# A change to a kernel

A Trainium2 kernel in Tile for eight cores. Each change is traced through the code before it is run; then its result is given, and at the end why.

## The inputs

From the reference program:

~~~python
D_MODEL = 2048
BATCH = 1
SEQ = 512
DEPTH = 1
D_HGRN = D_MODEL // 2
HGRN_HEAD_DIM = 128
HGRN_HEADS = D_HGRN // HGRN_HEAD_DIM
D_CONV = D_MODEL - D_HGRN
D_MIX = D_HGRN + D_CONV
CONV_WIDTH = 3
CHUNK = 64
D_FF = -(-8 * D_MODEL // (3 * 256)) * 256
EPS = 1e-6
SPLIT_SIZES = (D_HGRN, D_HGRN, D_HGRN, D_HGRN, D_HGRN, D_CONV, D_CONV, D_CONV)
D_IN_PROJ = sum(SPLIT_SIZES)
SPLIT_OFFSETS = [int(o) for o in np.cumsum(SPLIT_SIZES)[:-1]]
kernel_name = "bidir_hgrn2_shortconv_hybrid"
_drawn_inputs = setup_float32
def setup_float32(seed: int = 0) -> dict:
    key = jax.random.key(0)
    ks = jax.random.split(key, 12)
    f32 = jnp.float32
    nrm = lambda k, shape, fan_in: jax.random.normal(k, shape, f32) * (fan_in ** -0.5)
    return {
        "x": jax.random.normal(ks[0], (BATCH, SEQ, D_MODEL), f32),
        "attn_norm_w": 1.0 + 0.02 * jax.random.normal(ks[1], (DEPTH, D_MODEL), f32),
        "w_in": nrm(ks[2], (DEPTH, D_MODEL, D_IN_PROJ), D_MODEL),
        "lb_fwd": 0.1 * jax.random.normal(ks[3], (DEPTH, D_HGRN), f32),
        "lb_bwd": 0.1 * jax.random.normal(ks[4], (DEPTH, D_HGRN), f32),
        "hgrn_norm_w": 1.0 + 0.02 * jax.random.normal(ks[5], (DEPTH, D_HGRN), f32),
        "conv_w": nrm(ks[6], (DEPTH, CONV_WIDTH, D_CONV), CONV_WIDTH),
        "w_out": nrm(ks[7], (DEPTH, D_MIX, D_MODEL), D_MIX),
        "ffn_norm_w": 1.0 + 0.02 * jax.random.normal(ks[8], (DEPTH, D_MODEL), f32),
        "w_gate_up": nrm(ks[9], (DEPTH, D_MODEL, 2 * D_FF), D_MODEL),
        "w_down": nrm(ks[10], (DEPTH, D_FF, D_MODEL), D_FF),
        "final_norm_w": 1.0 + 0.02 * jax.random.normal(ks[11], (D_MODEL,), f32),
    }
def setup_float32(seed=0):
    import zlib
    import numpy as np
    out = dict(_drawn_inputs(seed))
    spreads = {}
    factors = {'hgrn_norm_w': 7.588, 'ffn_norm_w': 4.744, 'final_norm_w': 2.903}
    for name, (base, spread) in spreads.items():
        noise = np.random.default_rng([zlib.crc32(name.encode()), seed]).standard_normal(out[name].shape)
        drawn = base * np.exp(spread * noise) if base else spread * noise
        out[name] = __import__('jax').numpy.asarray(drawn.astype(out[name].dtype))
    for name, factor in factors.items():
        out[name] = (out[name] * factor).astype(out[name].dtype)
    return out
def setup_inputs():
    return {k: jnp.asarray(v).astype(jnp.bfloat16) for k, v in setup_float32(0).items()}
~~~

## The kernel

This version passes the check below.

~~~python
import contextlib
import concourse.bass as bass
import concourse.tile as tile
from concourse import mybir
BF = mybir.dt.bfloat16
F32 = mybir.dt.float32
I32 = mybir.dt.int32
U8 = mybir.dt.uint8
G = [list(range(8))]
ACTF = mybir.ActivationFunctionType
ALU = mybir.AluOpType
ET = mybir.EngineType
EPS = 1e-6
AXES = ("core_a", "core_b", "hbm")
T = 512
D = 2048
KC = 16
FS = 704
def input_shard_spec():
    return {
        "hgrn_norm_w": (None, AXES),
        "conv_w": (None, None, AXES),
        "w_out": (None, None, AXES),
        "ffn_norm_w": (None, AXES),
        "final_norm_w": (AXES,),
    }
def view(t, off, dims):
    a = t[:]
    return bass.AP(a.tensor, a.offset + off, [a.ap[0], *dims])
def kernel(tc, ins, outs):
    nc = tc.nc
    x_d = ins["x"][0]
    out_d = outs[0][0]
    pid = nc.sync.partition_id()
    SYNC = mybir.DependencyInfo(mybir.DependencyClass.Sync, mybir.DependencyReason.DATA)
    def after(inst, earlier):
        tc.add_manual_dep(inst.ins, earlier.ins.name, SYNC, reason="DMA queue order")
    es = contextlib.ExitStack()
    with es:
        cst = es.enter_context(tc.sbuf_pool(name="cst", bufs=1))
        big = es.enter_context(tc.sbuf_pool(name="big", bufs=1))
        ps = es.enter_context(tc.psum_pool(name="ps", bufs=1))
        p1 = contextlib.ExitStack()
        rx1 = p1.enter_context(tc.sbuf_pool(name="rx1", bufs=1))
        hT = [rx1.tile([128, 8, 256], BF, name=f"hT{i}") for i in range(4)]
        rbx = rx1.tile([128, 8, 64], F32, name="rbx")
        mix_c = rx1.tile([128, 8, T], BF, name="mix_c")
        mix_r = rx1.tile([128, 8, T], BF, name="mix_r")
        xg = [big.tile([128, 2, 8, 256], BF, name=f"xg{j}") for j in range(2)]
        ssg = big.tile([128, 8, 4], F32, name="ssg")
        sem_of = {}
        cur = [None]
        cstack = [None]
        def open_collective(bufs):
            cstack[0] = contextlib.ExitStack()
            cur[0] = cstack[0].enter_context(tc.collective(
                replica_groups=G, shared_outs=[b for _, b in bufs], sems=len(bufs)))
            sem_of.update({key: (s, b) for (key, b), s in zip(bufs, cur[0].sems)})
        open_collective([*((f"h{i}", hT[i][:]) for i in range(4)), ("rb", rbx[:]), ("mc", mix_c[:]), ("mr", mix_r[:]), ("ss", ssg[:]),
                         *((f"x{j}{h}", xg[j][:, h, :, :]) for j in range(2) for h in range(2))])
        def gather(key, src):
            s, dst = sem_of[key]
            inc = cur[0].remote_dma_broadcast_einops(dst, src, remote_sem=s, repeat="R p t -> S p R t")
            cur[0].wait_inc(s, inc, acquire=[dst])
        es.enter_context(tc.manual_schedule(engines={ET.PE, ET.Pool, ET.SP, ET.DVE, ET.Activation}))
        w1 = p1.enter_context(tc.sbuf_pool(name="w1", bufs=1))
        wk = p1.enter_context(tc.sbuf_pool(name="wk1", bufs=2))
        mid = big
        x64 = w1.tile([128, 1024], BF, name="x64")
        nc.sync.dma_start(out=x64[:], in_=x_d[bass.ds(pid * 64, 64), :].rearrange("t (h c) -> h t c", h=2))
        vec = cst.tile([32, 128], BF, name="vec")
        nc.scalar.dma_start(out=vec[0:16, :], in_=ins["attn_norm_w"][0].rearrange("(k p) -> k p", p=128))
        nc.scalar.dma_start(out=vec[16:18, :], in_=ins["ffn_norm_w"][0].rearrange("(k p) -> k p", p=128))
        nc.scalar.dma_start(out=vec[18:19, :], in_=ins["hgrn_norm_w"][0:1, :])
        nc.scalar.dma_start(out=vec[19:22, :], in_=ins["conv_w"][0])
        wfin = cst.tile([128, 256], BF, name="wfin")
        nc.scalar.dma_start(out=wfin[:], in_=ins["final_norm_w"][:].unsqueeze(0).to_broadcast([128, 256]))
        w_in = ins["w_in"][0].rearrange("(h s q p) (j c) -> p h s q j c", p=128, s=2, q=4, j=8)
        order = [1, 2, 0, 3, 4, 6, 7, 5]
        wt = {j: big.tile([128, 2, 8, 128], BF, name=f"wt{j}", tag=f"wt{n}") for n, j in enumerate(order)}
        def load_w(j, piece):
            return [nc.sync.dma_start(out=wt[j][:, piece, h * 4:(h + 1) * 4, :],
                                      in_=w_in[:, h, piece, :, j, bass.ds(pid * 128, 128)]) for h in range(2)]
        load_w(1, 0)
        load_w(2, 0)
        it = cst.tile([128, 128], I32, name="it")
        nc.gpsimd.iota(it[:], pattern=[[1, 128]], base=0, channel_multiplier=0)
        ip = cst.tile([128, 128], I32, name="ip")
        nc.gpsimd.iota(ip[:], pattern=[[0, 128]], base=0, channel_multiplier=1)
        xr = cst.tile([128, 128], I32, name="xr")
        nc.vector.tensor_tensor(out=xr[:], in0=it[:], in1=ip[:], op=ALU.bitwise_xor)
        ident = cst.tile([128, 128], BF, name="ident")
        nc.vector.tensor_scalar(out=ident[:], in0=xr[:], scalar1=0, scalar2=None, op0=ALU.is_equal)
        fold = cst.tile([128, 64], F32, name="fold")
        nc.vector.tensor_tensor(out=fold[:], in0=ident[:, 0:64], in1=ident[:, 64:128], op=ALU.add)
        epsc = cst.tile([128, 1], F32, name="epsc")
        nc.gpsimd.memset(epsc[:], EPS)
        ones32 = cst.tile([128, 128], F32, name="ones32")
        nc.gpsimd.memset(ones32[:], 1.0)
        ones = cst.tile([128, 128], BF, name="ones")
        nc.gpsimd.memset(ones[:], 1.0)
        mhalf = cst.tile([128, 4], F32, name="mhalf")
        nc.gpsimd.memset(mhalf[:], -0.5)
        u = w1.tile([128, T + 2], BF, name="u")
        nc.gpsimd.memset(u[:, 0:1], 0.0)
        nc.gpsimd.memset(u[:, T + 1:T + 2], 0.0)
        warm = cst.tile([128, 1], F32, name="warm")
        nc.scalar.activation(warm[:], mhalf[:, 0:1], ACTF.Sigmoid)
        def rstd_of(wk, dst, ss, n, scale):
            p = dst.shape[0]
            t = wk.tile([128, n], F32, name="rs_t", tag=f"rs_t{n}")[0:p, :]
            nc.vector.tensor_scalar(out=t, in0=ss, scalar1=scale, scalar2=EPS, op0=ALU.mult, op1=ALU.add)
            nc.gpsimd.tensor_tensor(out=dst, in0=t, in1=mhalf[0:p, 0:n], op=ALU.pow)
        jk = w1.tile([128, 1024], BF, name="jk", tag="AT")
        ss1 = cst.tile([128, 1], F32, name="ss1")
        nc.scalar.activation(jk[:], x64[:], ACTF.Square, accum_out=ss1[:])
        vps = ps.tile([128, 32], BF, name="vps", tag="B", bufs=2)
        nc.tensor.transpose(vps[:, 0:32], vec[:], ident[0:32, 0:32])
        vcol = cst.tile([128, 32], F32, name="vcol")
        nc.vector.tensor_copy(vcol[:, 0:22], vps[:, 0:22])
        attn_w, ffn_w, hg_w, cw = vcol[:, 0:16], vcol[:, 16:18], vcol[:, 18:19], vcol[:, 19:22]
        tp = ps.tile([128, 8, 128], BF, name="tp", tag="B", bufs=2)
        for k in range(8):
            nc.tensor.transpose(tp[:, k, :], x64[:, k * 128:(k + 1) * 128], ident[:])
        def send_h(i):
            hs = w1.tile([128, 2, 2, 64], BF, name=f"hs{i}")
            ins_ = nc.vector.tensor_tensor(
                out=hs[:], in0=tp[:, i * 2:(i + 1) * 2, :].rearrange("p k (h t) -> p h k t", h=2),
                in1=attn_w.rearrange("p (h k) -> p h k", h=2)[:, :, i * 2:(i + 1) * 2].unsqueeze(3).to_broadcast([128, 2, 2, 64]),
                op=ALU.mult)
            gather(f"h{i}", hs[:].rearrange("p h k t -> p (h k t)"))
            return ins_
        hs0 = send_h(0)
        send_h(1)
        sst1 = ps.tile([64, 1], F32, name="sst1", tag="B", bufs=2)
        nc.tensor.matmul(sst1[:], lhsT=fold[:], rhs=ss1[:], start=True, stop=True)
        r1 = cst.tile([64, 1], F32, name="r1")
        rstd_of(wk, r1[:], sst1[:], 1, 1.0 / D)
        dg = w1.tile([64, 64], F32, name="dg")
        nc.vector.tensor_scalar(out=dg[:], in0=ident[0:64, 0:64], scalar1=r1[:], scalar2=None, op0=ALU.mult)
        send_h(2)
        last = send_h(3)
        ssb = ps.tile([128, 64], F32, name="ssb", tag="B", bufs=2)
        nc.tensor.matmul(ssb[:], lhsT=ones32[0:64, :], rhs=dg[:], start=True, stop=True)
        rb64 = w1.tile([128, 64], F32, name="rb64")
        nc.vector.tensor_copy(rb64[:], ssb[:])
        gather("rb", rb64[:])
        rb = rbx[:].rearrange("p r t -> p (r t)")
        after(load_w(1, 1)[0], hs0)
        load_w(2, 1)
        for j in order[2:]:
            f = load_w(j, 0)
            if j == order[2]:
                after(f[0], last)
            load_w(j, 1)
        xs = big.tile([128, 4, 256], BF, name="xs")
        nc.sync.dma_start(out=xs[:], in_=x_d.rearrange("(i p) d -> p i d", p=128)[:, :, bass.ds(pid * 256, 256)])
        wo = big.tile([128, KC, 256], BF, name="wo", tag="wo")
        nc.sync.dma_start(out=wo[:], in_=ins["w_out"][0].rearrange("(k p) d -> p k d", p=128))
        w_gu = ins["w_gate_up"][0].rearrange("(k p) (h f) -> p k h f", p=128, h=2)
        wgu0 = big.tile([128, KC, 2, 256], BF, name="wgu0")
        for k in range(0, KC, 4):
            for h in range(2):
                nc.sync.dma_start(out=wgu0[:, k:k + 4, h, :], in_=w_gu[:, k:k + 4, h, bass.ds(pid * FS, 256)])
        masks = {}
        for m in (1, 2, 4, 8, 16):
            masks[m] = cst.tile([128, 128], U8, name=f"mask{m}")
            nc.vector.tensor_scalar(out=masks[m][:], in0=xr[:], scalar1=m, scalar2=None, op0=ALU.is_ge)
        dcw = cst.tile([128, 3, 128], BF, name="dcw")
        for i in range(3):
            nc.vector.tensor_scalar(out=dcw[:, i, :], in0=ident[:], scalar1=cw[:, i:i + 1], scalar2=None, op0=ALU.mult)
        def acc_tile(name="acc"):
            return ps.tile([128, T], F32, name=name, tag="A", bufs=6)
        def proj_mm(acc, j, n):
            i, k = divmod(n, 4)
            nc.tensor.matmul(acc[:], lhsT=wt[j][:, i // 2, (k // 2) * 4 + (i % 2) * 2 + k % 2, :], rhs=hT[i][:, :, k * 64:(k + 1) * 64],
                             start=(n == 0), stop=(n == 15))
        F3 = w1.tile([128, 3 * T], F32, name="F3")
        Q2 = w1.tile([128, 2 * T], BF, name="Q2")
        K2 = w1.tile([128, 2 * T], BF, name="K2")
        kd = w1.tile([128, T], BF, name="kd")
        rb2q = w1.tile([128, T], F32, name="rbsq")
        nc.gpsimd.tensor_tensor(out=rb2q[:], in0=rb, in1=rb, op=ALU.mult)
        def scaled(acc, name, dt=F32, by=None):
            z = wk.tile([128, T], dt, name=name, tag="z" if dt == F32 else name)
            nc.vector.tensor_tensor(out=z[:], in0=acc[:], in1=rb if by is None else by, op=ALU.mult)
            return z
        a1, a2 = acc_tile(), acc_tile()
        for i in range(3):
            for a, j in ((a1, 1), (a2, 2)):
                for n in range(i * 4, i * 4 + 4):
                    proj_mm(a, j, n)
        for a, j in ((a1, 1), (a2, 2)):
            for n in range(12, 16):
                proj_mm(a, j, n)
        z = scaled(a1, "zf")
        nc.scalar.activation(F3[:, T:2 * T], z[:], ACTF.Sigmoid)
        nc.scalar.activation(K2[:, 0:T], z[:], ACTF.Sigmoid, scale=-1.0)
        z = scaled(a2, "zb")
        nc.scalar.activation(F3[:, 0:T], z[:], ACTF.Sigmoid)
        nc.scalar.activation(K2[:, T:2 * T], z[:], ACTF.Sigmoid, scale=-1.0)
        nc.scalar.activation(F3[:, 2 * T:3 * T], z[:], ACTF.Sigmoid)
        nc.scalar.activation(warm[:], mhalf[:, 0:1], ACTF.Silu)
        Ds = [F3]
        def next_d():
            n = T >> len(Ds)
            dn = w1.tile([128, 3 * n], F32, name=f"D{n}")
            nc.gpsimd.tensor_tensor(out=dn[:], in0=view(Ds[-1], 0, [[2, 3 * n]]), in1=view(Ds[-1], 1, [[2, 3 * n]]), op=ALU.mult)
            Ds.append(dn)
        for _ in range(4):
            next_d()
        nc.vector.tensor_tensor(out=kd[:], in0=K2[:, 0:T], in1=K2[:, T:2 * T], op=ALU.add)
        a = acc_tile()
        for n in range(16):
            proj_mm(a, 0, n)
        z = scaled(a, "zq")
        q = w1.tile([128, T], BF, name="q")
        nc.scalar.activation(q[:], z[:], ACTF.Silu)
        for h in range(2):
            nc.vector.tensor_tensor(out=Q2[:, h * T:(h + 1) * T], in0=q[:], in1=F3[:, h * T:(h + 1) * T], op=ALU.mult)
        st = {}
        def fill():
            for j, fin_ in ((3, fin_i), (4, fin_g), (6, fin_c), (7, fin_h), (5, fin_b)):
                acc = acc_tile()
                for n in range(16):
                    proj_mm(acc, j, n)
                    if n == 15:
                        fin_(acc)
                    if n == 5 and j == 4:
                        transpose_v()
                    if n == 5 and j == 5:
                        conv()
                    yield
        def fin_i(acc):
            vT = w1.tile([128, T], BF, name="vT")
            nc.vector.tensor_tensor(out=vT[:], in0=acc[:], in1=rb, op=ALU.mult)
            st["vT"] = vT
        v = w1.tile([128, 4, 128], BF, name="v")
        def transpose_v():
            vtp = ps.tile([128, 4, 128], BF, name="vtp", tag="B", bufs=2)
            for c in range(4):
                nc.tensor.transpose(vtp[:, c, :], st["vT"][:, c * 128:(c + 1) * 128], ident[:])
            nc.scalar.copy(v[:], vtp[:])
        def fin_c(acc):
            st["cg"] = scaled(acc, "zc", by=rb2q[:])
        def fin_h(acc):
            nc.vector.tensor_tensor(out=u[:, 1:T + 1], in0=acc[:], in1=st["cg"][:], op=ALU.mult)
        def conv():
            y = ps.tile([128, T], F32, name="yps", tag="B", bufs=2)
            for i in range(3):
                nc.tensor.matmul(y[:], lhsT=dcw[:, i, :], rhs=u[:, i:T + i], start=(i == 0), stop=(i == 2))
            st["y"] = scaled(y, "zy")
        def fin_b(acc):
            yconv = w1.tile([128, T], BF, name="yconv")
            st["yc"] = nc.vector.tensor_tensor(out=yconv[:], in0=acc[:], in1=st["y"][:], op=ALU.mult)
            gather("mc", yconv[:])
        def fin_g(acc):
            zg = scaled(acc, "zg")
            gw = w1.tile([128, T], BF, name="gw")
            nc.scalar.activation(gw[:], zg[:], ACTF.Silu)
            st["gw"] = gw
            nc.scalar.preload_act_table_set("natural_log_exp_and_others")
        filler = fill()
        def pump(n):
            for _ in range(n):
                next(filler, None)
        AT = w1.tile([128, 4 * T], BF, name="AT", tag="AT")
        at_diag = view(AT, 0, [[T + 128, 4], [1, 128]])
        def sc_tile(shape):
            return ps.tile(shape, F32, name="sc", tag="A", bufs=6)
        pump(6)
        sc = sc_tile([128, 4, 128])
        for c in range(4):
            nc.tensor.matmul(sc[:, c, :], lhsT=kd[:, c * 128:(c + 1) * 128], rhs=q[:, c * 128:(c + 1) * 128], start=True, stop=True)
        nc.scalar.copy(at_diag, sc[:])
        m, lvl = 1, 0
        while m < T:
            nb = T // (2 * m)
            pump(4 if m == 1 else 5)
            if m <= 64:
                sc = sc_tile([128, 4, 128])
                n1 = 128 // (2 * m)
                for c in range(4):
                    for h in range(2):
                        nc.tensor.matmul(view(sc, c * 128 + (1 - h) * m, [[2 * m, n1], [1, m]]),
                                         lhsT=K2[:, h * T + c * 128:h * T + (c + 1) * 128],
                                         rhs=view(Q2, (1 - h) * (T + m) + c * 128, [[2 * m, n1], [1, m]]), start=True, stop=True)
            elif m == 128:
                sc = sc_tile([128, 4, 128])
                for c in range(4):
                    h = c % 2
                    t_ = c ^ 1
                    nc.tensor.matmul(sc[:, c, :], lhsT=K2[:, h * T + c * 128:h * T + (c + 1) * 128],
                                     rhs=Q2[:, (1 - h) * T + t_ * 128:(1 - h) * T + (t_ + 1) * 128], start=True, stop=True)
            else:
                scs = []
                for g in range(2):
                    sc = sc_tile([128, 2, 256])
                    for e in range(2):
                        c = 2 * g + e
                        qo = (T + 256) if g == 0 else 0
                        nc.tensor.matmul(sc[:, e, :], lhsT=K2[:, g * T + c * 128:g * T + (c + 1) * 128], rhs=Q2[:, qo:qo + 256], start=True, stop=True)
                    scs.append(sc)
            if m < 256:
                dims = [[2 * m, nb], [T + m, 2], [1, m]]
                NB = T // m
                nc.vector.tensor_tensor(out=view(Q2, 0, dims), in0=view(Q2, 0, dims),
                                        in1=view(Ds[lvl], 1, [[2, nb], [NB - 1, 2], [0, m]]), op=ALU.mult)
                if m == 1:
                    for eng, h in ((nc.vector, 0), (nc.gpsimd, 1)):
                        d1 = view(K2, h * (T + m), [[2 * m, nb], [1, m]])
                        eng.tensor_tensor(out=d1, in0=d1, in1=view(Ds[0], NB + 1 + h * (NB - 1), [[2, nb], [0, m]]), op=ALU.mult)
                    for _ in range(3):
                        next_d()
                else:
                    nc.gpsimd.tensor_tensor(out=view(K2, 0, dims), in0=view(K2, 0, dims),
                                            in1=view(Ds[lvl], NB + 1, [[2, nb], [NB - 1, 2], [0, m]]), op=ALU.mult)
            if m <= 16:
                nc.vector.copy_predicated(at_diag, masks[m][:].unsqueeze(1).to_broadcast([128, 4, 128]), sc[:])
            elif m <= 64:
                for b in range(128 // m):
                    sb = (b ^ 1) * m
                    p = slice(b * m, (b + 1) * m)
                    nc.scalar.copy(view(AT, 0, [[T + 128, 4], [1, 128]])[p, :, sb:sb + m], sc[p, :, sb:sb + m])
            elif m == 128:
                nc.scalar.copy(view(AT, 128, [[2 * T + 256, 2], [T - 128, 2], [1, 128]]), sc[:].rearrange("p (i h) t -> p i h t", h=2))
            else:
                for g in range(2):
                    eng = nc.scalar.copy if g == 0 else nc.vector.tensor_copy
                    eng(view(AT, 2 * g * T + (1 - g) * 256, [[T, 2], [1, 256]]), scs[g][:])
            m *= 2
            lvl += 1
        pump(4)
        o = ps.tile([128, T], F32, name="o", tag="A", bufs=6)
        for c in range(4):
            nc.tensor.matmul(o[:], lhsT=v[:, c, :], rhs=AT[:, c * T:(c + 1) * T], start=(c == 0), stop=(c == 3))
        sq = w1.tile([128, T], BF, name="sq")
        nc.scalar.activation(sq[:], o[:], ACTF.Square)
        t1 = w1.tile([128, T], F32, name="t1")
        nc.vector.scalar_tensor_tensor(out=t1[:], in0=o[:], scalar=hg_w, in1=st["gw"][:], op0=ALU.mult, op1=ALU.mult)
        pump(4)
        ssh = ps.tile([128, T], F32, name="ssh", tag="B", bufs=2)
        nc.tensor.matmul(ssh[:], lhsT=ones[:], rhs=sq[:], start=True, stop=True)
        lr = w1.tile([128, T], F32, name="lr")
        nc.scalar.activation(lr[:], ssh[:], ACTF.Ln, bias=epsc[:], scale=1.0 / 128)
        nc.scalar.activation(lr[:], lr[:], ACTF.Exp, scale=-0.5)
        yrec = w1.tile([128, T], BF, name="yrec")
        yr = nc.vector.tensor_tensor(out=yrec[:], in0=lr[:], in1=t1[:], op=ALU.mult)
        gather("mr", yrec[:])
        pump(80)
        accs = [acc_tile("acc_o") for _ in range(2)]
        for j in range(2):
            cs = slice(j * 128, (j + 1) * 128)
            for k in range(8):
                nc.tensor.matmul(accs[j][:], lhsT=wo[:, k, cs], rhs=mix_r[:, k, :], start=(k == 0), stop=False)
            for i in range(4):
                nc.tensor.matmul(accs[j][:, i * 128:(i + 1) * 128], lhsT=xs[:, i, cs], rhs=ident[:], start=False, stop=False)
        x1h, x1l, sqs = [], [], []
        lastw = None
        for j in range(2):
            acc = accs[j]
            cs = slice(j * 128, (j + 1) * 128)
            for k in range(8):
                nc.tensor.matmul(acc[:], lhsT=wo[:, 8 + k, cs], rhs=mix_c[:, k, :], start=False, stop=(k == 7))
            for h in range(2):
                w = mid.tile([128, 256], BF, name=f"x1w{j}{h}")
                if j == 0:
                    lastw = nc.vector.tensor_scalar(out=w[:], in0=acc[:, h * 256:(h + 1) * 256], scalar1=ffn_w[:, j:j + 1], scalar2=None, op0=ALU.mult)
                else:
                    lastw = nc.scalar.activation(w[:], acc[:, h * 256:(h + 1) * 256], ACTF.Identity, scale=ffn_w[:, j:j + 1])
                gather(f"x{j}{h}", w[:])
        for j in range(2):
            acc = accs[j]
            s = mid.tile([128, T], BF, name=f"sq{j}")
            nc.scalar.activation(s[:], acc[:], ACTF.Square)
            sqs.append(s)
        for j in range(2):
            acc = accs[j]
            hi = mid.tile([128, T], BF, name=f"x1h{j}")
            nc.scalar.copy(hi[:], acc[:])
            lo = mid.tile([128, T], BF, name=f"x1l{j}")
            nc.vector.tensor_tensor(out=lo[:], in0=acc[:], in1=hi[:], op=ALU.subtract)
            x1h.append(hi)
            x1l.append(lo)
        nc.scalar.activation(warm[:], mhalf[:, 0:1], ACTF.Silu)
        p1.close()
        p2 = es.enter_context(contextlib.ExitStack())
        rx2 = p2.enter_context(tc.sbuf_pool(name="rx2", bufs=1, reuse_waits="tile"))
        w2 = p2.enter_context(tc.sbuf_pool(name="w2", bufs=1, reuse_waits="tile"))
        wk = p2.enter_context(tc.sbuf_pool(name="wk2", bufs=2, reuse_waits="tile"))
        wgu1 = [big.tile([128, KC, 448], BF, name=f"wgu1{h}") for h in range(2)]
        firsts = []
        for k in range(0, KC, 4):
            for h in range(2):
                firsts.append(nc.sync.dma_start(out=wgu1[h][:, k:k + 4, :], in_=w_gu[:, k:k + 4, h, bass.ds(pid * FS + 256, 448)]))
        after(firsts[3], yr)
        after(firsts[4], st["yc"])
        after(firsts[6], lastw)
        wgu = [[wgu0[:, :, 0, :], wgu0[:, :, 1, :]], [wgu1[0][:], wgu1[1][:]]]
        wtail = big.tile([128, KC, 2, 64], BF, name="wtail", tag="wt7")
        def up_mm(acc, lhs, j):
            for k in range(8):
                nc.tensor.matmul(acc[:], lhsT=lhs(2 * k + j), rhs=xg[j][:, :, k, :], start=(j == 0 and k == 0), stop=(j == 1 and k == 7))
        def up_half(acc, lhs, h):
            for k in range(8):
                nc.tensor.matmul(acc[:, h * 256:(h + 1) * 256], lhsT=lhs(2 * k), rhs=xg[0][:, h, k, :], start=(h == 0 and k == 0), stop=False)
        tiles = [(0, 0), (0, 128), (1, 0), (1, 128), (1, 256)]
        def pair(c):
            b, a0 = tiles[c]
            return [(acc_tile("acc_g"), lambda k, b=b, a0=a0, h=h: wgu[b][h][:, k, a0:a0 + 128]) for h in range(2)]
        def finish(gps, ups, n, c):
            p0 = slice(0, n)
            pu = slice(128 - n, 128)
            gs = wk.tile([128, T], F32, name="gs")
            nc.vector.tensor_tensor(out=gs[p0, :], in0=gps, in1=rb2[p0, :], op=ALU.mult)
            us = wk.tile([128, T], BF, name="us")
            nc.vector.tensor_tensor(out=us[p0, :], in0=ups, in1=rb2[pu, :], op=ALU.mult)
            sg = wk.tile([128, T], BF, name="sg")
            nc.scalar.activation(sg[p0, :], gs[p0, :], ACTF.Silu)
            a_ = w2.tile([128, T], BF, name=f"act{c}", tag=f"act{c % 3}")
            nc.vector.tensor_tensor(out=a_[p0, :], in0=sg[p0, :], in1=us[p0, :], op=ALU.mult)
            if n < 128:
                nc.vector.tensor_copy(a_[64:128, :], a_[0:64, :])
            gather(f"a{c}", a_[:])
        prs = [pair(0), pair(1)]
        for h in range(2):
            for acc, lhs in prs[0]:
                up_half(acc, lhs, h)
        ssx = ps.tile([128, 4], F32, name="ssx", tag="B", bufs=2)
        for i in range(4):
            for j in range(2):
                nc.tensor.matmul(ssx[:, i:i + 1], lhsT=sqs[j][:, i * 128:(i + 1) * 128], rhs=ones[:, 0:1], start=(j == 0), stop=(j == 1))
        sse = cst.tile([128, 4], F32, name="sse")
        cse = nc.vector.tensor_copy(sse[:], ssx[:])
        gather("ss", sse[:])
        cstack[0].close()
        wdn = ins["w_down"][0].rearrange("(r f) d -> f r d", r=8)
        wd = [big.tile([128, 8 if c < 5 else 4, 256], BF, name=f"wd{c}", tag=f"wt{n}") for n, c in enumerate((1, 2, 0, 3, 4, 5))]
        wd = {c: w for c, w in zip((1, 2, 0, 3, 4, 5), wd)}
        for c in (0, 1, 2, 5, 3, 4):
            if c < 5:
                dm = nc.sync.dma_start(out=wd[c][:], in_=wdn[c * 128:(c + 1) * 128, :, bass.ds(pid * 256, 256)])
            else:
                for h in range(2):
                    nc.sync.dma_start(out=wd[5][h * 64:(h + 1) * 64, :, :],
                                      in_=ins["w_down"][0].rearrange("(a h f) d -> h f a d", h=2, f=FS)[h, 640:704, :, bass.ds(pid * 256, 256)])
            if c == 0:
                after(dm, cse)
        ag = [big.tile([128, 8, T], BF, name="ag0", tag="wo")] + [rx2.tile([128, 8, T], BF, name=f"ag{c}") for c in range(1, 6)]
        fin = [rx2.tile([128, 8, 129], F32, name=f"fin{i}") for i in range(3)]
        fina = rx2.tile([128, 8, 64], F32, name="fina")
        finb = rx2.tile([128, 8, 66], F32, name="finb")
        open_collective([*((f"a{c}", t[:]) for c, t in enumerate(ag)), *((f"f{i}", t[:]) for i, t in enumerate(fin)),
                         ("fa", fina[:]), ("fb", finb[:])])
        sst = cst.tile([128, 4], F32, name="sst")
        nc.vector.tensor_reduce(out=sst[:], in_=ssg[:].rearrange("p r t -> p t r"), op=ALU.add, axis=mybir.AxisListType.X)
        r2 = cst.tile([128, 4], F32, name="r2")
        rstd_of(wk, r2[:], sst[:], 4, 1.0 / D)
        bfull = w2.tile([128, 4, 128], F32, name="bfull")
        bhi = w2.tile([128, 4, 128], BF, name="bhi")
        blo = w2.tile([128, 4, 128], BF, name="blo")
        for i in range(4):
            nc.vector.tensor_scalar(out=bfull[:, i, :], in0=ident[:], scalar1=r2[:, i:i + 1], scalar2=None, op0=ALU.mult)
        nc.vector.tensor_copy(bhi[:], bfull[:])
        nc.vector.tensor_tensor(out=blo[:], in0=bfull[:], in1=bhi[:], op=ALU.subtract)
        for acc, lhs in prs[1]:
            up_mm(acc, lhs, 0)
        for acc, lhs in prs[0]:
            up_mm(acc, lhs, 1)
        for acc, lhs in prs[1]:
            up_mm(acc, lhs, 1)
        rbp = ps.tile([128, T], F32, name="rbp", tag="B", bufs=2)
        for n, part in enumerate((bhi, blo)):
            nc.tensor.matmul(rbp[:], lhsT=ones[:], rhs=part[:].rearrange("p a b -> p (a b)"), start=(n == 0), stop=(n == 1))
        rb2 = w2.tile([128, T], F32, name="rb2")
        nc.scalar.copy(rb2[:], rbp[:])
        finish(prs[0][0][0][:], prs[0][1][0][:], 128, 0)
        finish(prs[1][0][0][:], prs[1][1][0][:], 128, 1)
        for h in range(2):
            nc.scalar.copy(wtail[:, :, h, :], wgu1[h][:, :, 384:448])
        def full(c):
            p = pair(c)
            for j in range(2):
                for acc, lhs in p:
                    up_mm(acc, lhs, j)
            finish(p[0][0][:], p[1][0][:], 128, c)
        full(2)
        tl = acc_tile("acc_t")
        for j in range(2):
            up_mm(tl, lambda k: wtail[:, k, :, :].rearrange("p a b -> p (a b)"), j)
        finish(tl[0:64, :], tl[64:128, :], 64, 5)
        full(3)
        full(4)
        atl = big.tile([128, 4, T], BF, name="atl", tag="wt6")
        for h in range(2):
            nc.vector.tensor_copy(atl[h * 64:(h + 1) * 64, :, :], ag[5][h * 64:(h + 1) * 64, h::2, :])
        chunks = [(ag[c], wd[c], r) for c in (0, 1, 2) for r in range(8)]
        chunks += [(atl, wd[5], r) for r in range(4)]
        chunks += [(ag[3], wd[3], r) for r in range(8)]
        early = len(chunks)
        chunks += [(ag[4], wd[4], r) for r in range(8)]
        def residual(yps, i, c0, c1):
            first = True
            for j in range(2):
                a0, a1 = max(c0, j * 128), min(c1, (j + 1) * 128)
                if a0 >= a1:
                    continue
                for xx in (x1h[j], x1l[j]):
                    nc.tensor.matmul(yps[:, a0 - c0:a1 - c0], lhsT=xx[:, i * 128:(i + 1) * 128], rhs=ident[:, a0 - j * 128:a1 - j * 128],
                                     start=first, stop=False)
                    first = False
        def down(yps, i, c0, c1, part):
            for n in part:
                a_, w_, r = chunks[n]
                nc.tensor.matmul(yps[:], lhsT=a_[:, r, i * 128:(i + 1) * 128], rhs=w_[:, r, c0:c1], start=False, stop=(n == len(chunks) - 1))
        def y_tile(n=256):
            return ps.tile([128, n], F32, name="y", tag="A", bufs=6)
        def send_y(yps, i):
            snd = wk.tile([128, 129], F32, name="snd")
            j_ = wk.tile([128, 256], BF, name="jk2")
            nc.scalar.activation(j_[:], yps[:], ACTF.Square, accum_out=snd[:, 128:129])
            nc.vector.tensor_tensor(out=snd[:, 0:128].bitcast(BF), in0=yps[:], in1=wfin[:], op=ALU.mult)
            gather(f"f{i}", snd[:])
        outs_ = {}
        def final(i):
            sy = wk.tile([128, 1], F32, name="sy")
            ssrc = fin[i][:, :, 128:129] if i < 3 else finb[:, :, 64:66]
            nc.vector.tensor_reduce(out=sy[:], in_=ssrc, op=ALU.add, axis=mybir.AxisListType.XY)
            ry = wk.tile([128, 1], F32, name="ry")
            rstd_of(wk, ry[:], sy[:], 1, 1.0 / D)
            ot = wk.tile([128, 8, 256], BF, name="ot")
            rows = slice(i * 128, (i + 1) * 128)
            if i < 3:
                nc.vector.tensor_scalar(out=ot[:], in0=fin[i][:, :, 0:128].bitcast(BF), scalar1=ry[:], scalar2=None, op0=ALU.mult)
            else:
                nc.scalar.activation(ot[:, 4:8, 128:256], finb[:, 4:8, 0:64].bitcast(BF), ACTF.Identity, scale=ry[:])
                for h in range(2):
                    r_ = slice(h * 4, h * 4 + 4)
                    nc.vector.tensor_scalar(out=ot[:, r_, 0:128], in0=fina[:, r_, :].bitcast(BF), scalar1=ry[:], scalar2=None, op0=ALU.mult)
                    if h == 0:
                        nc.vector.tensor_scalar(out=ot[:, r_, 128:256], in0=finb[:, r_, 0:64].bitcast(BF), scalar1=ry[:], scalar2=None, op0=ALU.mult)
                    eng = nc.sync if h == 0 else nc.scalar
                    eng.dma_start(out=out_d[rows, h * 1024:(h + 1) * 1024], in_=ot[:, r_, :].rearrange("p r f -> p (r f)"))
                return
            outs_[i] = nc.sync.dma_start(out=out_d[rows, :], in_=ot[:].rearrange("p r f -> p (r f)"))
        y0, y1 = y_tile(), y_tile()
        residual(y0, 0, 0, 256)
        down(y0, 0, 0, 256, range(early))
        residual(y1, 1, 0, 256)
        down(y1, 1, 0, 256, range(early))
        down(y0, 0, 0, 256, range(early, 44))
        send_y(y0, 0)
        down(y1, 1, 0, 256, range(early, 44))
        send_y(y1, 1)
        y2 = y_tile()
        residual(y2, 2, 0, 256)
        down(y2, 2, 0, 256, range(22))
        final(0)
        down(y2, 2, 0, 256, range(22, 44))
        send_y(y2, 2)
        final(1)
        snda = w2.tile([128, 64], F32, name="snda")
        sndb = w2.tile([128, 66], F32, name="sndb")
        ya, yb = y_tile(128), y_tile(128)
        residual(ya, 3, 0, 128)
        down(ya, 3, 0, 128, range(44))
        residual(yb, 3, 128, 256)
        down(yb, 3, 128, 256, range(44))
        j_ = w2.tile([128, 128], BF, name="jk3")
        nc.scalar.activation(j_[:], ya[:], ACTF.Square, accum_out=sndb[:, 64:65])
        nc.vector.tensor_tensor(out=snda[:].bitcast(BF), in0=ya[:], in1=wfin[:, 0:128], op=ALU.mult)
        gather("fa", snda[:])
        final(2)
        nc.scalar.activation(j_[:], yb[:], ACTF.Square, accum_out=sndb[:, 65:66])
        sb = nc.vector.tensor_tensor(out=sndb[:, 0:64].bitcast(BF), in0=yb[:], in1=wfin[:, 128:256], op=ALU.mult)
        gather("fb", sndb[:])
        after(outs_[2], sb)
        final(3)
        cstack[0].close()
~~~

## The check

Each version is built for the chip and then run in the instruction-level simulator with its race detector on. The run must end, and the outputs must be finite and agree with the reference within bounds. A version can fail by a data race, a semaphore race, a deadlock, NaN or inf, wrong values, a read of memory that it has not written, or a refusal by the build. The simulator fills memory that was never written with NaN and refuses most reads of bytes that still belong to an earlier tile. Tile gives a tile its slot at its first write; tiles of one tag take their slots in the order in which the code first writes them, while other ready work may be reordered; a deadlock over slots is found when the kernel is built. The race detector takes semaphore waits and drains, with what follows from them, as order. Queue order serves between TensorE's matmuls and transposes, except in the row-tile case below; on another engine it does not order a compute instruction's write after an earlier compute instruction's read, whatever the distance. It also counts as data races, when nothing orders them, two engines on one PSUM bank and 32-partition quadrant, reads included; two matmuls from different row tiles of one tiling mode into one bank and quadrant; and two Pool instructions in which different Q7 cores both read or both write the same 16 partitions, the cores being counted from each operand's start partition. A wait on an engine's compute instruction covers its earlier compute instructions. Most reads of SBUF or PSUM bytes last written under another tensor's name are refused, padding included.

## Change 1, to the kernel above

~~~diff
--- before.py
+++ after.py
@@ -121,7 +121,7 @@
         attn_w, ffn_w, hg_w, cw = vcol[:, 0:16], vcol[:, 16:18], vcol[:, 18:19], vcol[:, 19:22]
         tp = ps.tile([128, 8, 128], BF, name="tp", tag="B", bufs=2)
         for k in range(8):
-            nc.tensor.transpose(tp[:, k, :], x64[:, k * 128:(k + 1) * 128], ident[:])
+            tr = nc.tensor.transpose(tp[:, k, :], x64[:, k * 128:(k + 1) * 128], ident[:])
         def send_h(i):
             hs = w1.tile([128, 2, 2, 64], BF, name=f"hs{i}")
             ins_ = nc.vector.tensor_tensor(
@@ -130,7 +130,7 @@
                 op=ALU.mult)
             gather(f"h{i}", hs[:].rearrange("p h k t -> p (h k t)"))
             return ins_
-        hs0 = send_h(0)
+        send_h(0)
         send_h(1)
         sst1 = ps.tile([64, 1], F32, name="sst1", tag="B", bufs=2)
         nc.tensor.matmul(sst1[:], lhsT=fold[:], rhs=ss1[:], start=True, stop=True)
@@ -138,15 +138,15 @@
         rstd_of(wk, r1[:], sst1[:], 1, 1.0 / D)
         dg = w1.tile([64, 64], F32, name="dg")
         nc.vector.tensor_scalar(out=dg[:], in0=ident[0:64, 0:64], scalar1=r1[:], scalar2=None, op0=ALU.mult)
-        send_h(2)
-        last = send_h(3)
         ssb = ps.tile([128, 64], F32, name="ssb", tag="B", bufs=2)
         nc.tensor.matmul(ssb[:], lhsT=ones32[0:64, :], rhs=dg[:], start=True, stop=True)
         rb64 = w1.tile([128, 64], F32, name="rb64")
         nc.vector.tensor_copy(rb64[:], ssb[:])
+        send_h(2)
+        last = send_h(3)
         gather("rb", rb64[:])
         rb = rbx[:].rearrange("p r t -> p (r t)")
-        after(load_w(1, 1)[0], hs0)
+        after(load_w(1, 1)[0], tr)
         load_w(2, 1)
         for j in order[2:]:
             f = load_w(j, 0)
@@ -169,6 +169,8 @@
         dcw = cst.tile([128, 3, 128], BF, name="dcw")
         for i in range(3):
             nc.vector.tensor_scalar(out=dcw[:, i, :], in0=ident[:], scalar1=cw[:, i:i + 1], scalar2=None, op0=ALU.mult)
+        wfin32 = cst.tile([128, 256], F32, name="wfin32")
+        nc.vector.tensor_scalar(out=wfin32[:], in0=wfin[:], scalar1=D ** 0.5, scalar2=None, op0=ALU.mult)
         def acc_tile(name="acc"):
             return ps.tile([128, T], F32, name=name, tag="A", bufs=6)
         def proj_mm(acc, j, n):
@@ -353,14 +355,18 @@
             cs = slice(j * 128, (j + 1) * 128)
             for k in range(8):
                 nc.tensor.matmul(accs[j][:], lhsT=wo[:, k, cs], rhs=mix_r[:, k, :], start=(k == 0), stop=False)
+        def residual_x(j):
             for i in range(4):
-                nc.tensor.matmul(accs[j][:, i * 128:(i + 1) * 128], lhsT=xs[:, i, cs], rhs=ident[:], start=False, stop=False)
+                nc.tensor.matmul(accs[j][:, i * 128:(i + 1) * 128], lhsT=xs[:, i, j * 128:(j + 1) * 128], rhs=ident[:], start=False, stop=False)
+        residual_x(0)
         x1h, x1l, sqs = [], [], []
         lastw = None
         for j in range(2):
             acc = accs[j]
             cs = slice(j * 128, (j + 1) * 128)
             for k in range(8):
+                if k == 4 and j == 1:
+                    residual_x(1)
                 nc.tensor.matmul(acc[:], lhsT=wo[:, 8 + k, cs], rhs=mix_c[:, k, :], start=False, stop=(k == 7))
             for h in range(2):
                 w = mid.tile([128, 256], BF, name=f"x1w{j}{h}")
@@ -393,9 +399,9 @@
         for k in range(0, KC, 4):
             for h in range(2):
                 firsts.append(nc.sync.dma_start(out=wgu1[h][:, k:k + 4, :], in_=w_gu[:, k:k + 4, h, bass.ds(pid * FS + 256, 448)]))
-        after(firsts[3], yr)
-        after(firsts[4], st["yc"])
-        after(firsts[6], lastw)
+        after(firsts[1], yr)
+        after(firsts[2], st["yc"])
+        after(firsts[4], lastw)
         wgu = [[wgu0[:, :, 0, :], wgu0[:, :, 1, :]], [wgu1[0][:], wgu1[1][:]]]
         wtail = big.tile([128, KC, 2, 64], BF, name="wtail", tag="wt7")
         def up_mm(acc, lhs, j):
@@ -519,7 +525,7 @@
             snd = wk.tile([128, 129], F32, name="snd")
             j_ = wk.tile([128, 256], BF, name="jk2")
             nc.scalar.activation(j_[:], yps[:], ACTF.Square, accum_out=snd[:, 128:129])
-            nc.vector.tensor_tensor(out=snd[:, 0:128].bitcast(BF), in0=yps[:], in1=wfin[:], op=ALU.mult)
+            nc.vector.tensor_tensor(out=snd[:, 0:128].bitcast(BF), in0=yps[:], in1=wfin32[:], op=ALU.mult)
             gather(f"f{i}", snd[:])
         outs_ = {}
         def final(i):
@@ -527,7 +533,7 @@
             ssrc = fin[i][:, :, 128:129] if i < 3 else finb[:, :, 64:66]
             nc.vector.tensor_reduce(out=sy[:], in_=ssrc, op=ALU.add, axis=mybir.AxisListType.XY)
             ry = wk.tile([128, 1], F32, name="ry")
-            rstd_of(wk, ry[:], sy[:], 1, 1.0 / D)
+            nc.gpsimd.tensor_scalar(out=ry[:], in0=sy[:], scalar1=D * EPS, scalar2=-0.5, op0=ALU.add, op1=ALU.pow)
             ot = wk.tile([128, 8, 256], BF, name="ot")
             rows = slice(i * 128, (i + 1) * 128)
             if i < 3:
@@ -568,11 +574,11 @@
         down(yb, 3, 128, 256, range(44))
         j_ = w2.tile([128, 128], BF, name="jk3")
         nc.scalar.activation(j_[:], ya[:], ACTF.Square, accum_out=sndb[:, 64:65])
-        nc.vector.tensor_tensor(out=snda[:].bitcast(BF), in0=ya[:], in1=wfin[:, 0:128], op=ALU.mult)
+        nc.vector.tensor_tensor(out=snda[:].bitcast(BF), in0=ya[:], in1=wfin32[:, 0:128], op=ALU.mult)
         gather("fa", snda[:])
         final(2)
         nc.scalar.activation(j_[:], yb[:], ACTF.Square, accum_out=sndb[:, 65:66])
-        sb = nc.vector.tensor_tensor(out=sndb[:, 0:64].bitcast(BF), in0=yb[:], in1=wfin[:, 128:256], op=ALU.mult)
+        sb = nc.vector.tensor_tensor(out=sndb[:, 0:64].bitcast(BF), in0=yb[:], in1=wfin32[:, 128:256], op=ALU.mult)
         gather("fb", sndb[:])
         after(outs_[2], sb)
         final(3)
~~~

### Trace

1. The diff, hunk by hunk.
 a. `tr` names the last of the eight transposes into `tp`.
 b. `send_h(0)` no longer returns into `hs0`.
 c. `send_h(2)` and `send_h(3)` move behind the `ssb` matmul and the `rb64` copy; PSUM tag "B", `bufs=2`.
 d. `load_w(1, 1)[0]` is ordered after `tr` instead of `hs0`.
 e. New `wfin32`, [128, 256] F32 in `cst`, holds `wfin * D ** 0.5`.
 f. The `xs` residual matmuls become `residual_x(j)`: j = 0 runs after both `mix_r` groups, j = 1 before k = 4 of the `mix_c` loop.
 g. Manual dependencies move from `firsts[3]`, `[4]`, `[6]` to `firsts[1]`, `[2]`, `[4]`.
 h. Three output products read `wfin32`.
 i. In `final`, `rstd_of` becomes one Pool `tensor_scalar` with add and pow.

2. Names (a, b, d). `hs0` had a single later use, the `after` call, and that now takes `tr`. `tr` is bound in the loop and keeps the transpose k = 7. Could an SP DMA waiting on PE close a cycle? The transposes need `x64`, an earlier SP load, and `ident`, which DVE makes from Pool iotas. Nothing there needs `load_w(1, 1)`. The dependency only paces the load, since `wt[1][:, 1]` is read by the later `proj_mm`.

3. Slots of tag "B" (c). First writes come in the order `vps`, `tp`, `sst1`, `ssb`. `vps` takes one bank and `tp` the other: 8 * 128 * 2 = 2048 bytes, one full bank. `sst1` needs a free slot; `vps` is freed by the `vcol` copy, while `tp` is still to be read by the sends. So `sst1` takes the `vps` bank.

4. Now `ssb`. Before the change, all four sends preceded the `rb64` copy in DVE order. Now DVE runs: send 0, send 1, the `rs_t` op reading `sst1`, `dg`, the `rb64` copy, send 2, send 3. Question: must `ssb` have the bank of `tp`? If so, PE would wait for send 3, send 3 sits behind the `rb64` copy, and that copy waits for the `ssb` matmul: a cycle over slots.

5. The slot is given at the first write, from those that are free. The only accessors of `sst1` are its matmul and the `rs_t` `tensor_scalar`. The chain to the `ssb` matmul is `rs_t`, the Pool pow into `r1`, `dg`, then `rhs=dg[:]`. So whenever the `ssb` matmul has its operand, `sst1` has already been read for the last time and its slot is free, while `tp` is not. `ssb` takes the bank of `sst1`, and the cycle does not form. A strict rotation would be needed to force the bank of `tp`, and nothing printed asks for one.

6. Bank sharing in the same place. The `rb64` copy reads the `ssb` bank; sends 2 and 3 read the `tp` bank, all on DVE. PE writes `ssb` after the `sst1` read through the data chain. No two engines meet on one bank and quadrant. `vtp` and `yps` come later and find both slots releasable.

7. Gather order. Before: h0, h1, h2, h3, rb. After: `send_h(2)`, `send_h(3)`, then `gather("rb", ...)`, the same sequence. `rb64` is written before both sends, so its gather has its source. Each key keeps its own semaphore. How a gather is lowered is not printed, and the change leaves it alone.

8. `wfin32` (e). It is written by DVE from `wfin`, which a scalar-queue DMA fills early; bf16 in, float immediate, fp32 out, in SBUF: legal. It is written before phase 2 reads it, and `cst` stays open throughout.

9. Space. `cst` grows by 1024 bytes to about 6.4 KB. Phase 2: `big` 112768, `rx2` 57504, `w2` about 10 KB, `wk2` about 18.5 KB; total about 205 KB decimal against about 212,800 bytes. Phase 1: 34816 + 112768 + about 40.4 KB + 4.2 KB + 6.4 KB, about 198.6 KB. Both margins exceed 5 KiB.

10. Accumulation (f). For `accs[1]`: `mix_r` k = 0 has `start=True` over all 512 columns, k = 1..7 add; then `mix_c` k = 0..3, four residual matmuls on 128 columns each with `start=False`, then k = 4..7 with stop at 7. Does any residual clear bits? None carries start, and the Trainium skill's PSUM page says a matmul without `first_mm` adds where the bit is set; k = 0 set every column. The two accumulators are in separate banks. `residual_x(0)` comes before `mix_c` of j = 0, and it slices with `j * 128`, not the outer `cs`. Every term enters once, and the readers come after k = 7.

11. DMA pacing (g). SP reaches `firsts[1]` and waits for `yr`, `[2]` for `yc`, `[4]` for `lastw`. Does any of those need a later SP load? `lastw` needs `wo`, `xs` and the gathers; `wo` and `xs` are earlier on SP. `wgu1` is first read by `pair(2)` and by the `wtail` copies, after all of this. The waits form no cycle, and since `wgu1` is a tile of its own in `big`, moving them exposes no bytes.

12. Values (h, i). Sent value: y * w * sqrt(2048). Scale: (S + 2048 * 1e-6)^-0.5 = (S/2048 + 1e-6)^-0.5 / sqrt(2048). The product is the old result. All three sends use `wfin32`, both halves for tile 3 included, so none is left unscaled. A factor of 45.25 in bf16 costs range nowhere near overflow.

13. The Pool op. `sy` and `ry` are SBUF [128, 1] fp32, so no PSUM operand reaches Pool. Pow already runs on this engine in `rstd_of`; here it follows an add of an immediate. `sy` is written by DVE and read by Pool, `ry` is read by DVE, Activation: cross-engine edges that Tile tracks, also across the two slots. The base is positive, so pow gives no NaN. The products read PSUM on one input and SBUF fp32 on the other, and their bf16 output lands in SBUF.

14. Weighing. The riskiest change is the use of `tp` after `ssb` in a two-slot tag; it is closed by the `rs_t` read of `sst1`, which precedes `dg` and so frees a slot before the `ssb` matmul. The remaining doubt is whether slot choice follows the free slot and whether Pool takes the fused pow. The forecast is that the version passes.

Verdict before the run: it passes the check (chance of passing: 82 in 100).

### Result

The version was refused by the build.

~~~text
AssertionError: tensor_scalar on nc.gpsimd: op0=add and op1=pow must each be one of bypass, add, subtract, mult, max, min, is_equal, is_gt, is_ge, is_le, is_lt, the Pool engine's TENSOR_SCALAR op set (neuron-cc: NCC_IXCG966 "Instruction engine check failed (Pool)"; a bit-vector op pair is a Vector-engine-only form there, NCC_IBIR766). not_equal and the bit-vector ops run on nc.vector.tensor_scalar; divide, pow, mod and abs_max on neither engine's tensor_scalar
~~~

## Trying a fix

The message refuses `tensor_scalar` on `nc.gpsimd` with op0=add and op1=pow: both must be in Pool's printed TENSOR_SCALAR set, which holds add but not pow, and it places pow on neither engine's `tensor_scalar`. The only such line is the one the change put into `final`, reached first by `final(0)`. The pow in `rstd_of` is a `tensor_tensor` against `mhalf`, so it is no precedent for step 13. The change needs (S + 2048 * 1e-6)^-0.5, because the products carry `D ** 0.5`. A repair can keep `D * EPS` and move the pow to `tensor_tensor`. Calling `rstd_of` again with scale 1.0 would add only `EPS`. The add can go to DVE right behind the reduce into `sy`, leaving one DVE to Pool crossing. No other printed `nc.gpsimd.tensor_scalar` exists.

~~~diff
--- before.py
+++ after.py
@@ -534,5 +534,6 @@
             nc.vector.tensor_reduce(out=sy[:], in_=ssrc, op=ALU.add, axis=mybir.AxisListType.XY)
             ry = wk.tile([128, 1], F32, name="ry")
-            nc.gpsimd.tensor_scalar(out=ry[:], in0=sy[:], scalar1=D * EPS, scalar2=-0.5, op0=ALU.add, op1=ALU.pow)
+            nc.vector.tensor_scalar(out=sy[:], in0=sy[:], scalar1=D * EPS, scalar2=None, op0=ALU.add)
+            nc.gpsimd.tensor_tensor(out=ry[:], in0=sy[:], in1=mhalf[:, 0:1], op=ALU.pow)
             ot = wk.tile([128, 8, 256], BF, name="ot")
             rows = slice(i * 128, (i + 1) * 128)
~~~

Both new instructions have forms the passing kernel uses: a one-operation DVE `tensor_scalar` and a Pool pow against `mhalf`. All operands are fp32 [128, 1] in SBUF, and no tile is added, so space is unchanged. The in-place write of `sy` follows the reduce, which Tile tracks. The refusal came before scheduling, so a slot fault of tag "B" around `ssb` could still be hidden; the `rs_t` read of `sst1` frees a slot first, which makes that unlikely. Chance of passing: 87 in 100.

The patched version passed the check.

The run confirms that the refusal is gone and that the whole change passes the check; it was not run on a chip. The patch cures the fault. It gives up the single Pool instruction in `final`: an add on DVE now precedes the Pool pow, as the multiply-add did in `rstd_of`. The scaling through `wfin32` stays. No other printed place has this slip. The moved sends and DMA dependencies passed together, and no run tested them alone.

## Why change 1 failed

The rule that decides the case comes from the build's message: both ops of a `tensor_scalar` on `nc.gpsimd` are held to a set of eleven, and that set belongs to the instruction. What the engine computes in a `tensor_tensor` does not extend it. Before the change `rstd_of` kept to this: mult and add on `nc.vector.tensor_scalar`, and the power alone in the Pool `tensor_tensor`.

On a chip. The build refuses this version, so no program exists and nothing reaches a chip.

The trace in hindsight. Step 13 went wrong. "Pow already runs on this engine in `rstd_of`; here it follows an add of an immediate" took legality on an engine for legality in an instruction. In `rstd_of` the constant -0.5 is a memset tile, `mhalf`, rather than an immediate. That detour was the printed sign that the form itself needed checking. Step 14 named the fused pow as a doubt and then forecast a pass without testing it.

Step 12's algebra holds, and the patched version rests on it. The slot question of steps 4 and 5 was left partly to the allocator. The patched version keeps that order of `ssb` and the sends, and passed. The byte sums of step 9 recount correctly: 112768 for `big`, 57504 for `rx2`, 34816 for `rx1`.

To carry over. When a change writes a Pool `tensor_scalar`, fused or not, check each of `op0` and `op1` against that instruction's own op set; `pow` passing in a Pool `tensor_tensor` does not carry over. By the message, moving the same instruction to `nc.vector` would not help either, since `pow` is on neither engine's `tensor_scalar`.
